# A change to a kernel

A Trainium2 kernel in raw Bass. Each change is traced through the code before it is run; then its result is given, and at the end why.

## The inputs

From the reference program:

~~~python
D_MODEL = 1024
BATCH = 1
SEQ = 256
DEPTH = 2
POOL_WINDOWS = (2, 4, 8, 16)
POOL_GROUP_DIM = D_MODEL // 8
POOL_WIDTH = POOL_GROUP_DIM * len(POOL_WINDOWS)
ATTN_HEADS = 8
ATTN_HEAD_DIM = 64
ATTN_WIDTH = ATTN_HEADS * ATTN_HEAD_DIM
DILATED_BRANCHES = ((128, 1), (512, 4), (2048, 16))
ATTN_BLOCK = 128
EVEN_IN_WIDTH = POOL_WIDTH + 3 * ATTN_WIDTH
MIX_WIDTH = POOL_WIDTH + ATTN_WIDTH
SSM_EXPAND = 2
SSM_INNER = SSM_EXPAND * D_MODEL
SSM_HEAD_DIM = 64
SSM_HEADS = SSM_INNER // SSM_HEAD_DIM
SSM_GROUPS = 8
SSM_STATE = 128
SSM_CONV = 4
SSM_CHUNK = 128
SSM_CONV_DIM = SSM_INNER + 2 * SSM_GROUPS * SSM_STATE
SSM_IN_WIDTH = SSM_INNER + SSM_CONV_DIM + SSM_HEADS
PEER_HEADS = 8
PEER_N_KEYS = 128
PEER_N_EXPERTS = PEER_N_KEYS * PEER_N_KEYS
PEER_KEY_DIM = 256
PEER_HALF = PEER_KEY_DIM // 2
PEER_TOPK = 16
PEER_TOKEN_BLOCK = 128
PEER_V_SCALE = PEER_HEADS ** -0.5
N_EVEN = (DEPTH + 1) // 2
N_ODD = DEPTH // 2
EPS = 1e-6
~~~

The reference program's inputs, by name, type and shape:

~~~text
x: float32 [1, 256, 1024]
attn_norm: float32 [2, 1024]
ffn_norm: float32 [2, 1024]
even_w_in: float32 [1, 1024, 2048]
pool_w: float32 [1, 4, 128, 128]
pool_scale: float32 [1, 512]
q_gain: float32 [1, 64]
k_gain: float32 [1, 64]
even_w_out: float32 [1, 1024, 1024]
ssm_w_in: float32 [1, 1024, 6176]
conv_w: float32 [1, 4, 4096]
conv_b: float32 [1, 4096]
dt_bias: float32 [1, 32]
a_log: float32 [1, 32]
d_skip: float32 [1, 32]
gate_gain: float32 [1, 2048]
ssm_w_out: float32 [1, 2048, 1024]
peer_w_q: float32 [2, 1024, 2048]
peer_sub_keys: float32 [2, 2, 128, 128]
peer_u: float32 [2, 16384, 1024]
peer_v: float32 [2, 16384, 1024]
~~~

## The kernel

This version passes the check below. Parts that the changes do not touch are left out, as marked.

~~~python
import math
from contextlib import ExitStack
import numpy as np
import concourse.bass as bass
from concourse import mybir
P = 128
D = 1024
KD = D // P
SEQ = 256
NBLK = SEQ // P
DEPTH = 2
POOL_WINDOWS = (2, 4, 8, 16)
NWIN = len(POOL_WINDOWS)
POOL_W = D // 8 * NWIN
HEADS, HD = 8, 64
AW = HEADS * HD
BRANCHES = ((128, 1), (512, 4), (2048, 16))
EPS = 1e-6
SH, SP_, SG, SN, TAPS = 32, 64, 8, 128, 4
SI = SH * SP_
DBUF = 2
BANKS = 2
HPG = SH // SG
GW = HPG * SP_
XBC = SI + 2 * SG * SN
XT = XBC // P
PH, NK, HALF, TOPK = 8, 128, 128, 16
M16 = 2 * PH
WHOLE = TOPK // 2
CAND = WHOLE * TOPK + TOPK - WHOLE
SLOTS = PH * TOPK
CW = 512
CH = KD * CW
NEG = -1.0e30
RING = 10
GROUP = 2
DIAGS = 2 * GROUP
BODY = TOPK
GROUPS = BODY // GROUP
STEPS = SLOTS // BODY
NWB = 2
L0_CHUNKS = 4 + 2 + 4
L1_CHUNKS = 8 + 4 + 4 + 4
CHUNKS = (L0_CHUNKS, L1_CHUNKS)
STAGED = RING // 2
LATE_CHUNK = 4
KEPT = (7, 13)
# ... lines 48 to 63 left out
HOMES = list(homes())
T_IN0 = 3
T_ATT = T_IN0 + 14
# ... lines 67 to 69 left out
T_CB = T_IN1 + 32 + 4
T_SCAN = T_CB + 6
T_YT = T_SCAN + 30
T_OUT1 = T_YT + 4
OUT_LAG = 5
T_END1 = T_OUT1 + 16 + OUT_LAG + 1
T_END = (T_END0, T_END1)
T_Q, T_PART = 3, 4
T_QUERIES = T_Q + T_PART * PH
PHASES = DEPTH * NBLK
START = [0]
for _phase in range(PHASES):
    START.append(START[-1] + T_END[_phase // NBLK] + T_QUERIES)
EARLY_HEADS = 4
T_EARLY = T_END0 + T_Q + T_PART * EARLY_HEADS - 1
QUERIED_BY = 14
ASKED_BY = (121, 126)
HALF_P = P // 2
AHEAD = RING // GROUP
SIDE_SLOTS = (
# ... lines 90 to 95 left out
FIRST_SIDE = GROUP + 2
KNOTS = [(0, T_EARLY + 1), (QUERIED_BY - 1, START[1])]
# ... lines 98 to 103 left out
ROUTE_PARTS = 4
ROUTE_LEAD, ROUTE_STEP = 20, 3
ROUTE_DUE = []
# ... lines 107 to 113 left out
C_ID, C_TRI, C_STRI, C_IOTA = 0, P, 2 * P, 3 * P
C_FOLD = C_IOTA + TOPK
C_GAIN = C_FOLD + HALF_P
C_END = C_GAIN + DEPTH * KD
# ... lines 118 to 130 left out
        before = ((lag + P >= 0) & (lag + P < w)) / w
# ... lines 132 to 134 left out
def attention_bias():
    dist = np.arange(P)[:, None] + P - np.arange(2 * P)[None, :]
    count = np.zeros((P, 2 * P))
    for window, dilation in BRANCHES:
        count += (dist >= 0) & (dist <= window) & (dist % dilation == 0)
    logs = np.where(count > 0, np.log(np.maximum(count, 1)), NEG)
    slopes = 2.0 ** (-8.0 * np.arange(1, HEADS + 1) / HEADS)
    bias = -slopes[None, :, None] * dist[:, None, :] + logs[:, None, :]
    return np.ascontiguousarray(bias.reshape(P, HEADS * 2 * P).astype(np.float32))
def build_trunk(nc, io):
    f32, u32 = mybir.dt.float32, mybir.dt.uint32
    ALU = mybir.AluOpType
    ACT = mybir.ActivationFunctionType
    AX = mybir.AxisListType.X
    ctx = ExitStack()
    with ctx:
        def sb(name, cols, dt=f32):
            return ctx.enter_context(nc.sbuf_tensor(name, [P, cols], dt))[:, :]
        def bank(name):
            return ctx.enter_context(nc.psum_tensor(name, [P, CW], f32))[:, :]
        sems = {}
        def sem(name):
            if name not in sems:
                sems[name] = ctx.enter_context(nc.semaphore(name))
            return sems[name]
        h = sb("h", NBLK * D).rearrange("p (b d) -> p b d", b=NBLK)
        hn = sb("hn", NBLK * D).rearrange("p (b d) -> p b d", b=NBLK)
# ... lines 162 to 177 left out
        gate = sb("gate", NBLK * SLOTS)
        stat = sb("stat", 128)
        norm_root = stat[:, 127:128]
        mixer_root = stat[:, 126:127]
        eA = sb("eA", SH)
        ident = cst[:, C_ID:C_ID + P]
        tri = cst[:, C_TRI:C_TRI + P]
        stri = cst[:, C_STRI:C_STRI + P]
        iota16 = cst[:, C_IOTA:C_IOTA + 16]
        folded = cst[:, C_FOLD:C_FOLD + HALF_P]
# ... lines 188 to 194 left out
        SCRATCH = 11776
        scratch = sb("scratch", SCRATCH)
        class Carve:
            def __init__(self, start=0, end=SCRATCH):
                self.at, self.end = start, end
            def __call__(self, size, pattern=None, **dims):
                part = scratch[:, self.at:self.at + size]
                self.at += size
                assert self.at <= self.end, self.at
                return part.rearrange(pattern, **dims) if pattern else part
        cut = Carve()
        qk = cut(2 * AW, "p (i c) -> p i c", i=2)
        qT_att = cut(4 * P, "p (n t) -> p n t", n=4)
        probs = cut(2 * CW, "p (n c) -> p n c", n=2)
        qk_sq = probs[:, 0]
        probsT = (cut(CW), qk[:, 0])
        mixedT = cut(NWIN * P, "p (n c) -> p n c", c=P)
        mixT = cut(8 * P, "p (k t) -> p k t", k=8)
        bias_t = cut(HEADS * 2 * P, "p (h k) -> p h k", h=HEADS)
        bands = cut(3 * NWIN * P, "p (k n c) -> p k n c", k=3, n=NWIN)
        pool_w = cut(NWIN * P, "p (n c) -> p n c", c=P)
        pool_in = cut(NBLK * AW, "p (b c) -> p b c", b=NBLK)
        v_rows = cut(NBLK * AW, "p (b c) -> p b c", b=NBLK)
        kT = cut(4 * SEQ, "p (n t) -> p n t", n=4)
        cut = Carve()
        conv_in = cut(2 * 4 * (P + TAPS - 1), "p (n j t) -> p n j t", n=2, j=4)
        cut.at = 0
        xdtw = cut(SI)
        cut.at = 0
        decay = cut(DBUF * CW, "p (n r l) -> p n r l", n=DBUF, r=HPG)
        cut.at = 2 * 4 * (P + TAPS - 1)
        xT = cut(2 * CW, "p (n c) -> p n c", n=2)
        bcT = cut(2 * SG * P, "p (g t) -> p g t", g=2 * SG)
        x_rows = cut(SI)
        y = x_rows
        b_rows = cut(SG * SN)
        xdt = cut(SI)
        dtv = cut(8 * SH, "p (n c) -> p n c", n=8)
        y_tmp = b_rows[:, 0:GW]
        y_square = b_rows[:, GW:GW + CW]
        yT = bcT
        cb = bcT[:, 0:SG]
        state = cut(SG * GW, "p (g c) -> p g c", g=SG)
        carry = cut(XT * (TAPS - 1), "p (t c) -> p t c", t=XT)
        cut = Carve()
        odd_sums = cut(D)
        cut = Carve()
        qT = cut(M16 * P, "p (m t) -> p m t", m=M16)
        squares = cut(D)
        scores = sb("scores", M16 * NK).rearrange("p (m k) -> p m k", m=M16)
        cand = sb("cand", CAND)
        onehot = sb("onehot", 2 * TOPK * TOPK)
        top_s = sb("top_s", 2 * TOPK)
        top_i = sb("top_i", 2 * TOPK, u32)
        top_if = sb("top_if", 2 * TOPK)
        best = sb("best", TOPK)
        best_pos = sb("best_pos", TOPK, u32)
        pos_hi = sb("pos_hi", TOPK, u32)
        pos_lo = sb("pos_lo", TOPK, u32)
        pos_f = sb("pos_f", 3 * TOPK)
        picked = sb("picked", 2 * TOPK)
        expd = sb("expd", TOPK)
        acc = [[bank(f"acc{rows}{half}") for half in range(2)] for rows in range(2)]
        act_banks = [bank(f"act_bank{n}") for n in range(BANKS)]
        dve_banks = [bank(f"dve_bank{n}") for n in range(BANKS)]
        def gain_rows(layer):
            return io["gains"][layer:layer + 1].to_broadcast([P, D])
        block = ctx.enter_context(nc.Block())
        class Lane:
            def __init__(self, eng, own):
                self.eng, self.own, self.count, self.seen = eng, own, {}, {}
            def start(self, instruction, name=None):
                name = name or self.own
                self.count[name] = self.count.get(name, 0) + 1
                instruction.then_inc(sem(name), 1)
                return name, self.count[name]
            def after(self, started):
                self.eng.wait_ge(sem(started[0]), started[1])
            def __call__(self, instruction, name=None):
                self.after(self.start(instruction, name))
            def tell(self, name):
                self.eng.sem_inc(sem(name), 1)
            def need(self, name):
                self.seen[name] = self.seen.get(name, 0) + 1
                self.eng.wait_ge(sem(name), self.seen[name])
        class Emptier:
            def __init__(self, eng, kind, banks):
                self.eng, self.kind, self.banks, self.n = eng, kind, banks, 0
            def take(self):
                self.eng.wait_ge(sem(self.kind + "_full"), self.n + 1)
                self.n += 1
                return self.banks[(self.n - 1) % BANKS]
        class Side:
            def __init__(self, steps):
                self.steps, self.tick = steps, 0
            def upto(self, tick):
                while self.tick <= tick:
                    self.tick = next(self.steps, math.inf)
                return self
        def head_groups(b):
            per = 4 // (b + 1)
            return [list(range(odd + 2 * at, HEADS, 2))[:per] for at in range(0, HEADS // 2, per) for odd in (0, 1)]
        def pace(phase, n):
            return float(np.interp(phase * SLOTS + n, *zip(*KNOTS)))
        def routes_due(phase, n):
            return sum(due <= phase * SLOTS + n for due in ROUTE_DUE) - 1
        def one_after_another(side):
            for phase in range(PHASES):
                yield START[phase] + 0.5
                for tick in side(*divmod(phase, NBLK)):
                    yield START[phase] + tick
        def all_routes(route):
            for phase in range(PHASES):
                for hd in range(PH):
                    for part in route(*divmod(phase, NBLK), hd):
                        yield (phase * PH + hd) * ROUTE_PARTS + part
# ... lines 311 to 345 left out
        def _(pool):
            pool.dma_start(rowc, io["rows"].to_broadcast([P, 2 * HD + 3 * SH])).then_inc(sem("rows_loaded"), 16)
            pool.wait_ge(sem("chunk_in1"), 16)
            pool.dma_start(bias_t, io["bias"].rearrange("p (h k) -> p h k", h=HEADS)).then_inc(sem("bias_loaded"), 16)
# ... lines 350 to 373 left out
        def _(pe):
# ... lines 375 to 377 left out
            def fill(kind):
                n = jobs[kind]
                if n >= BANKS:
                    pe.wait_ge(sem(kind + "_emptied"), n - BANKS + 1)
                jobs[kind] = n + 1
                return (act_banks if kind == "act" else dve_banks)[n % BANKS]
            def emptied(kind, number=None):
                pe.wait_ge(sem(kind + "_emptied"), number or jobs[kind])
# ... lines 386 to 399 left out
            def chunk_free():
                kind = HOMES[chunks[0] - 1][0]
                pe.sem_inc(sem({"ring": "staged_free", "wbuf": "chunks_free", "kept": "kept_used"}[kind]), 1)
            def chunk_used(kind):
                pe.wait_ge(sem(kind + "_full"), jobs[kind])
                chunk_free()
            def row_products(out, lhsT, w, first=True, last=True, cols=CW, tick=None, halfway=None, tiles=range(KD)):
                for k in tiles:
                    ins = pe.matmul(out[:, 0:cols], lhsT[:, k], w[:, k], start=first and k == tiles[0],
                                    stop=last and k == tiles[-1])
                    if tick is not None and k % 2 and k < tiles[-1]:
                        yield tick + k // 2 + 1
                    if halfway and k == KD // 2 - 1:
                        halfway()
                return ins
            def column_products(out, w, tick, tiles=range(CW // P)):
                for n, j in enumerate(tiles):
                    if n:
                        yield tick + n
                    for k in range(KD):
                        ins = pe.matmul(out[:, n * P:(n + 1) * P], w[:, k, j * P:(j + 1) * P], hnT[:, k],
                                        start=k == 0, stop=k == KD - 1)
                return ins
            def transposes(src, n, kind="act"):
                out = fill(kind)
                for j in range(n):
                    ins = pe.transpose(out[:, j * P:(j + 1) * P], src[:, j * P:(j + 1) * P], ident)
                ins.then_inc(sem(kind + "_full"), 1)
            def mixer0(b):
# ... lines 429 to 433 left out
                def score(heads):
                    keys = (b + 1) * P
                    out = fill("dve")
                    for j, hd in enumerate(heads):
                        off = hd % 2 * HD
                        ins = pe.matmul(out[:, j * keys:(j + 1) * keys], qT_att[off:off + HD, hd // 2],
                                        kT[off:off + HD, hd // 2, 0:keys], start=True, stop=True)
                    ins.then_inc(sem("dve_full"), 1)
                def first_scores():
                    emptied("act", qk_in)
                    score(groups[0])
                    score(groups[1])
                def other_half():
                    if b == 0:
                        pe.wait_ge(sem("chunk_in0"), 16)
# ... lines 449 to 483 left out
                def probs_transposes(i):
                    lane.need("probs_ready")
                    transposes(probs[:, i % 2], 4)
                    return jobs["act"]
                def mixed(i, transposed):
                    emptied("act", transposed)
                    out = fill("act")
                    for j, hd in enumerate(groups[i]):
                        off = hd % 2 * HD
                        for k in range(b + 1):
                            tile = j * (b + 1) + k
                            ins = pe.matmul(out[off:off + HD, j * P:(j + 1) * P],
                                            v_rows[:, k, hd * HD:(hd + 1) * HD],
                                            probsT[i % 2][:, tile * P:(tile + 1) * P], start=k == 0, stop=k == b)
                    ins.then_inc(sem("act_full"), 1)
                if b == 0:
                    done = [probs_transposes(0)]
                    emptied("dve", pooled)
                    w_out, out = [next_chunk()], [fill("dve")]
                    yield from row_products(out[0], mixT, w_out[0], last=False, tiles=range(NWIN))
                    done.append(probs_transposes(1))
                    for i in range(2):
                        mixed(i, done[i])
                    w_out.append(next_chunk())
                    out.append(fill("dve"))
                    yield from row_products(out[1], mixT, w_out[1], last=False, tiles=range(NWIN))
                    emptied("act")
                    for n in range(2):
                        ins = yield from row_products(out[n], mixT, w_out[n], first=False, tiles=range(NWIN, KD))
                        ins.then_inc(sem("dve_full"), 1)
                    pe.wait_ge(sem("dve_full"), jobs["dve"])
                    pe.sem_inc(sem("staged_free"), 2)
                    return
                for i in range(len(groups)):
                    yield T_ATT + 3 * i + 4
# ... lines 519 to 533 left out
            def mixer1(b):
                yield 1
                lane.need("hn_ready")
                for half in range(2):
                    transposes(hn[:, b, half * CW:(half + 1) * CW], 4, "dve")
                yield T_IN1 - 2
                emptied("dve")
# ... lines 541 to 544 left out
                for c in range(8):
                    at = T_IN1 + 4 * c
                    yield at
                    if c == 1:
                        lane.need("da_ready")
                        out = fill("dve")
                        pe.matmul(out[:, 0:SH], tri, dtv[:, 1], start=True, stop=True)
                        pe.matmul(out[:, SH:2 * SH], stri, dtv[:, 1], start=True, stop=True
                                  ).then_inc(sem("dve_full"), 1)
                    if c >= 2:
                        lane.need("conv_ready")
                        d = c - 2
                        transposes(xT[:, d % 2] if d < 4 else
                                   bcT[:, (d - 4) * 4:(d - 3) * 4].rearrange("p g t -> p (g t)"), 4)
                    w = next_chunk()
                    out = fill("act")
                    ins = yield from column_products(out, w, at)
                    ins.then_inc(sem("act_full"), 1)
                    chunk_used("act")
                yield T_CB
                lane.need("bc_ready")
                for half in range(2):
                    out = fill("dve")
                    for j in range(4):
                        g = half * 4 + j
                        ins = pe.matmul(out[:, j * P:(j + 1) * P], bcT[:, g], bcT[:, SG + g], start=True, stop=True)
                    ins.then_inc(sem("dve_full"), 1)
                    yield T_CB + 1
                if b + 1 < NBLK:
                    lane.need("xdtw_ready")
                    for half in range(4):
                        yield T_CB + 2 + half
                        out = fill("act")
                        for j in range(2):
                            g = half * 2 + j
                            ins = pe.matmul(out[:, j * GW:(j + 1) * GW], b_rows[:, g * SN:(g + 1) * SN],
                                            xdtw[:, g * GW:(g + 1) * GW], start=True, stop=True)
                        ins.then_inc(sem("act_full"), 1)
                    pe.wait_ge(sem("act_full"), jobs["act"])
                    pe.sem_inc(sem("xdtw_taken"), 1)
                def decays(g):
                    out = fill("dve")
                    for r in range(HPG):
                        head = g * HPG + r
                        ins = pe.matmul(out[:, r * P:(r + 1) * P], dtv[:, 1, head:head + 1].to_broadcast([P, P]),
                                        tri, start=True, stop=True)
                    ins.then_inc(sem("dve_full"), 1)
                def group_out(g):
                    lane.need("weights_ready")
                    out = fill("dve")
                    for r in range(HPG):
                        head = g * HPG + r
                        ins = pe.matmul(out[:, r * SP_:(r + 1) * SP_], decay[:, g % DBUF, r],
                                        xdt[:, head * SP_:(head + 1) * SP_], start=True, stop=True)
                    if b:
                        ins = pe.matmul(out[:, GW:2 * GW], bcT[:, SG + g], state[:, g], start=True, stop=True)
                    ins.then_inc(sem("dve_full"), 1)
                for g in range(SG + 1):
                    yield T_SCAN + 3 * g
                    if g < SG:
                        decays(g)
                        if g % 2 == 0:
                            w = next_chunk()
                            out_z = fill("act")
                    for part in range(2):
                        yield T_SCAN + 3 * g + 1 + part
                        if part == 0 and g:
                            group_out(g - 1)
                        if g < SG:
                            for k in range(4 * (g % 2) + 2 * part, 4 * (g % 2) + 2 * part + 2):
                                ins = pe.matmul(out_z, hnT[:, k], w[:, k], start=k == 0, stop=k == KD - 1)
                    if g < SG and g % 2:
                        ins.then_inc(sem("act_full"), 1)
                        chunk_used("act")
                for c in range(4):
                    if c % 2 == 0:
                        yield T_YT + c
                        if c == 0:
                            lane.need("y_ready")
                    transposes(y[:, c * CW:(c + 1) * CW], 4, "dve")
                yTk = yT.rearrange("p (half k) t -> p half k t", half=2)
                for n in range(2):
                    for half in range(2):
# ... lines 628 to 635 left out
                        if half:
                            ins.then_inc(sem("dve_full"), 1)
                            chunk_used("dve")
                        else:
                            lane(ins)
                            chunk_free()
            def queries(layer, b, base):
                yield base + 1
                for half in range(2):
                    lane.need("hn_ready")
                    transposes(hn[:, b, half * CW:(half + 1) * CW], 4)
                for hd in range(PH):
                    at = base + T_Q + T_PART * hd
# ... lines 649 to 663 left out
                    for i in range(2):
                        ins = pe.matmul(out[:, i * NK:(i + 1) * NK], qT[:, 2 * hd + i], keysT[:, layer, i],
                                        start=True, stop=True)
                    ins.then_inc(sem("act_full"), 1)
            def side(layer, b):
                yield from (mixer1 if layer else mixer0)(b)
                yield from queries(layer, b, T_END[layer])
            def sum_pair(g, q, start=False, stop=False):
                pe.wait_ge(sem("diag_ready"), g * GROUPS + (q + 1))
                last = [None, None]
# ... lines 674 to 685 left out
            def experts(phase, beside):
                first = phase * STEPS * GROUPS
                for n in range(SLOTS + GROUP):
                    if n == GROUP and phase:
                        pe.wait_ge(sem("acc_read"), phase)
                        pe.wait_ge(sem("odd_copied"), phase)
                    if n >= GROUP and n % GROUP == GROUP - 1:
                        at = n // GROUP - 1
                        sum_pair((first + at) // GROUPS, at % GROUPS, start=at == 0, stop=at == SLOTS // GROUP - 1)
                    if n < SLOTS:
                        beside.upto(pace(phase, n))
# ... lines 697 to 704 left out
        def _(act):
            lane = Lane(act, "act_own")
            banks_in = Emptier(act, "act", act_banks)
            def f(out, in_, func, name=None, **more):
                lane(act.activation(out, in_, func, **more), name)
            def empty(out, func=ACT.Copy, pattern=None, cols=CW, scale=1.0, **dims):
                src = banks_in.take()[:, 0:cols]
                f(out, src.rearrange(pattern, **dims) if pattern else src, func, "act_emptied", scale=scale)
            def mixer0(b):
                yield T_IN0 + 12
# ... lines 715 to 718 left out
                def exp_scores(i):
                    lane.need("scores_biased")
                    f(probs[:, i % 2], probs[:, i % 2], ACT.Exp)
                    lane.tell("scores_exp")
                def take_mixed(heads):
                    off, n = heads[0] % 2 * HD, len(heads)
                    first = NWIN + heads[0] // 2
                    src = banks_in.take()[off:off + HD, 0:n * P].rearrange("p (k t) -> p k t", k=n)
                    f(mixT[off:off + HD, first:first + n], src, ACT.Copy, "act_emptied")
                groups = head_groups(b)
                yield T_ATT + 1
                exp_scores(0)
                if b == 0:
# ... lines 732 to 737 left out
                    for heads in groups:
                        take_mixed(heads)
                    return
                yield T_IN0 + 16
                empty(v_rows[:, b], scale=mixer_root)
# ... lines 743 to 752 left out
            def mixer1(b):
                yield T_IN1 - 1
                lane.need("dt_abs")
                f(dtv[:, 6], dtv[:, 2], ACT.Exp, scale=-1.0)
                f(dtv[:, 6], dtv[:, 6], ACT.Ln, bias=1.0)
                lane.tell("dt_log")
                def silu(d):
                    act.wait_ge(sem("conv_done"), 8 * b + d + 1)
                    if d < 4:
                        f(xT[:, d % 2], xT[:, d % 2], ACT.Silu)
                    else:
                        f(bcT[:, (d - 4) * 4:(d - 3) * 4].rearrange("p g t -> p (g t)"), xT[:, d % 2], ACT.Silu)
                    lane.tell("conv_ready" if d < 6 else "c_ready")
                for c in range(8):
                    yield T_IN1 + 4 * c + 4
                    src = banks_in.take()
                    f(conv_in[:, c % 2, :, TAPS - 1:], src.rearrange("p (j t) -> p j t", j=4), ACT.Copy)
                    for j in range(4):
                        t = 4 * c + j
                        started = lane.start(act.activation(
                            xT[:, c % 2, j * P:(j + 1) * P], src[:, j * P:(j + 1) * P], ACT.Identity,
                            bias=conv_b[:, t:t + 1], scale=taps[:, t, TAPS - 1:TAPS]), "act_emptied" if j == 3 else None)
                    lane.after(started)
                    lane.tell("conv_loaded")
                    if 1 <= c < 7:
                        d = c - 1
                        empty(x_rows[:, d * CW:(d + 1) * CW] if d < 4 else b_rows[:, (d - 4) * CW:(d - 3) * CW])
                    yield T_IN1 + 4 * c + 7
                    silu(c)
                    if c == 1:
                        lane.need("sums_ready")
                        f(dtv[:, 5:7].rearrange("p n c -> p (n c)"), dtv[:, 3:5].rearrange("p n c -> p (n c)"), ACT.Exp)
                        lane.tell("decay_factors")
                lane.tell("bc_ready")
                if b + 1 < NBLK:
                    for half in range(4):
                        yield T_CB + 2 + half
                        empty(state[:, 2 * half:2 * half + 2], pattern="p (g c) -> p g c", g=2)
                for g in range(SG):
                    yield T_SCAN + 3 * g + 2
                    lane.need("decay_args")
                    f(decay[:, g % DBUF], decay[:, g % DBUF], ACT.Exp)
                    lane.tell("decay_exp")
                    if g % 2:
                        c = g // 2
                        yield T_SCAN + 3 * g + 3
                        if c >= 2:
                            act.wait_ge(sem("z_used"), 4 * b + c - 1)
                        empty(xT[:, c % 2], ACT.Silu)
                        lane.tell("z_ready")
            def queries(layer, b, base):
                yield base + 2
                for n in range(2):
                    empty(hnT[:, 4 * n:4 * n + 4], pattern="p (k t) -> p k t", k=4)
                if layer == 0 and b == NBLK - 1:
                    act.dma_start(gains, gain_rows(1)).then_inc(sem("gain_loaded1"), 16)
                for hd in range(PH):
                    at = base + T_Q + T_PART * hd
                    yield at + 2
                    empty(qT[:, 2 * hd:2 * hd + 2], pattern="p (m t) -> p m t", cols=2 * P, m=2)
                    yield at + 3
                    if hd == 0:
                        lane.need("root_ready")
                    if layer or b:
                        lane.need("scores_taken")
                    f(scores[:, 2 * hd:2 * hd + 2], banks_in.take()[:, 0:2 * NK].rearrange("p (m k) -> p m k", m=2),
                      ACT.Copy, "act_emptied", scale=norm_root)
                    lane.tell("scores_ready")
            def side(layer, b):
                yield from (mixer1 if layer else mixer0)(b)
                yield from queries(layer, b, T_END[layer])
            def route(layer, b, hd):
                yield 2
                lane.need("best_ready")
                f(expd, expd, ACT.Exp)
                lane.tell("best_exp")
            def take_gelu(g, q):
                cols = slice(q * GROUP, (q + 1) * GROUP)
                act.wait_ge(sem("dot_done"), g * BODY + (q + 1) * GROUP)
                act.activation(acts[:, cols], dots[:, cols], ACT.Gelu).then_inc(sem("gelu_done"), 1)
            def make_diagonals(g, q):
                act.wait_ge(sem("coef_done"), g * GROUPS + (q + 1))
                for rows in range(2):
                    act.wait_ge(sem(f"pairs_summed{rows}"), g * GROUPS + (q + 1 + AHEAD - DIAGS // GROUP))
                for s in range(GROUP):
                    ins = act.activation(diag[:, (q * GROUP + s) % DIAGS], folded, ACT.Copy,
                                         scale=coefs[:, q * GROUP + s:q * GROUP + s + 1])
                ins.then_inc(sem("diag_ready"), 1)
            def copy_odd(phase):
                for rows in range(2):
                    act.wait_ge(sem(f"pairs_summed{rows}"), (phase + 1) * STEPS * GROUPS + AHEAD)
                for half in range(2):
                    for rows in range(2):
                        part = slice(rows * HALF_P, (rows + 1) * HALF_P)
                        home = slice((1 - rows) * HALF_P, (2 - rows) * HALF_P)
                        started = lane.start(act.activation(odd_sums[part, half * CW:(half + 1) * CW],
                                                            acc[rows][half][home], ACT.Copy))
                lane.after(started)
                lane.tell("odd_copied")
            def experts(phase, beside, routes):
                first = phase * STEPS
                for n in range(SLOTS):
# ... lines 855 to 860 left out
                    if n % GROUP == GROUP - 1:
                        make_diagonals(g, q)
                    if n == GROUP - 1 and phase:
                        copy_odd(phase - 1)
            act.wait_ge(sem("consts_loaded"), 16)
# ... lines 866 to 873 left out
        def _(dve):
            lane = Lane(dve, "dve_own")
            banks_in = Emptier(dve, "dve", dve_banks)
            def tt(out, in0, in1, op=ALU.mult, name=None):
                lane(dve.tensor_tensor(out, in0, in1, op), name)
            def ts(out, in0, s1, s2, op0, op1=None, name=None):
                more = () if op1 is None else (op1,)
                lane(dve.tensor_scalar(out, in0, s1, s2, op0, *more), name)
            def stt(out, in0, scalar, in1, op0, op1, name=None):
                lane(dve.scalar_tensor_tensor(out, in0, scalar, in1, op0, op1), name)
            def add_to_stream(b, n, src, name):
                part = h[:, b, n * CW:(n + 1) * CW]
                tt(part, part, src, ALU.add, name)
            def inverse_root(n):
                v, r, t = stat[:, 0:n], stat[:, 32:32 + n], stat[:, 48:48 + n]
                ts(t.bitcast(u32), v.bitcast(u32), 1, None, ALU.logical_shift_right)
                ts(r.bitcast(u32), t.bitcast(u32), -1.0, float(0x5F3759DF), ALU.mult, ALU.add)
                for _ in range(3):
                    stt(t, r, -0.5, r, ALU.mult, ALU.mult)
                    tt(t, t, v)
                    stt(r, t, 1.5, r, ALU.add, ALU.mult)
            def square_sum(b, out):
                lane(dve.tensor_tensor_reduce(out=out, in0=h[:, b], in1=h[:, b], scale=1.0, scalar=0.0,
                                              op0=ALU.mult, op1=ALU.add, accum_out=stat[:, 0:1]))
            def row_root():
                ts(stat[:, 0:1], stat[:, 0:1], 1.0 / D, EPS, ALU.mult, ALU.add)
                inverse_root(1)
            def mean_square(b, out):
                square_sum(b, out)
                row_root()
            def take_transposed(layer):
                dve.wait_ge(sem("consts_loaded"), 16)
                for n in range(2):
                    part = slice(4 * n, 4 * n + 4)
                    tt(hnT[:, part], banks_in.take().rearrange("p (k t) -> p k t", k=4),
                       mixer_gain[:, layer, part].unsqueeze(2).to_broadcast([P, 4, P]), name="dve_emptied")
            def with_gain(layer, b, half):
                if half == 0:
                    dve.wait_ge(sem(f"gain_loaded{layer}"), 16)
                part = slice(half * CW, (half + 1) * CW)
                tt(hn[:, b, part], h[:, b, part], gains[:, part])
                lane.tell("hn_ready")
            def mixer0(b):
# ... lines 917 to 943 left out
                def pool_out():
                    dve.wait_ge(sem("cols_loaded"), 16)
                    tt(mixT[:, 0:NWIN], banks_in.take().rearrange("p (n t) -> p n t", n=NWIN),
                       pool_scale.unsqueeze(2).to_broadcast([P, NWIN, P]), name="dve_emptied")
                def bias_scores(i):
                    if i >= 2:
                        lane.need("probs_taken")
                    out = banks_in.take()
                    for j, hd in enumerate(groups[i]):
                        cols = slice(j * keys, (j + 1) * keys)
                        stt(probs[:, i % 2, cols], out[:, cols], HD ** -0.5, bias_t[:, hd, 2 * P - keys:],
                            ALU.mult, ALU.add, "dve_emptied" if hd == groups[i][-1] else None)
                    part = probs[:, i % 2].rearrange("p (j k) -> p j k", k=keys)
                    n = len(groups[i])
                    top = stat[:, 64:64 + n]
                    lane(dve.reduce_max(top, part, AX))
                    tt(part, part, top.unsqueeze(2).to_broadcast([P, n, keys]), ALU.subtract)
                    lane.tell("scores_biased")
                yield T_ATT
                bias_scores(0)
                for i, group in enumerate(groups):
# ... lines 965 to 973 left out
                    n = len(group)
                    total = stat[:, 68:68 + n]
                    part = probs[:, i % 2].rearrange("p (j k) -> p j k", k=keys)
                    lane(dve.reduce_sum(total, part, AX))
                    lane(dve.reciprocal(total, total))
                    tt(part, part, total.unsqueeze(2).to_broadcast([P, n, keys]))
                    lane.tell("probs_ready")
                yield T_ATT + 14
                for n in range(2):
                    lane.need("probs_taken")
                for n in range(2):
                    yield T_OUT0 + 4 * n + 4
                    add_to_stream(b, n, banks_in.take(), "dve_emptied")
                    if n == 0:
                        with_gain(0, b, n)
            def mixer1(b):
                mean_square(b, hn[:, b])
                yield 0.6
                ts(hn[:, b], h[:, b], stat[:, 32:33], None, ALU.mult)
                lane.tell("hn_ready")
                yield 2
                take_transposed(1)
                yield T_IN1 - 1
                tt(dtv[:, 0], banks_in.take()[:, 0:SH], dt_bias, ALU.add, "dve_emptied")
                stt(dtv[:, 2], dtv[:, 0], -1.0, dtv[:, 0], ALU.mult, ALU.max)
                lane.tell("dt_abs")
                yield T_IN1
                lane.need("dt_log")
                stt(dtv[:, 0], dtv[:, 0], 0.0, dtv[:, 6], ALU.max, ALU.add)
                stt(dtv[:, 1], dtv[:, 0], -1.0, eA, ALU.mult, ALU.mult)
                lane.tell("da_ready")
                for c in range(8):
                    yield T_IN1 + 4 * c + 5
                    lane.need("conv_loaded")
                    tiles = conv_in[:, c % 2]
                    tails = carry[:, 4 * c:4 * c + 4]
                    if b:
                        lane(dve.tensor_copy(tiles[:, :, 0:TAPS - 1], tails))
                    else:
                        lane(dve.memset(tiles[:, :, 0:TAPS - 1], 0.0))
                        lane(dve.tensor_copy(tails, tiles[:, :, P:]))
                    if c == 1:
                        lane(dve.tensor_copy(dtv[:, 3:5].rearrange("p n c -> p (n c)"), banks_in.take()[:, 0:2 * SH]),
                             "dve_emptied")
                        lane.tell("sums_ready")
                    for pair in range(2):
                        for tap in range(TAPS - 1):
                            for j in (2 * pair, 2 * pair + 1):
                                t = 4 * c + j
                                out = xT[:, c % 2, j * P:(j + 1) * P]
                                if tap:
                                    lane.after((done[0], done[1] - 1))
                                done = lane.start(dve.scalar_tensor_tensor(
                                    out, tiles[:, j, tap:tap + P], taps[:, t, tap:tap + 1], out, ALU.mult, ALU.add))
                        lane.after(done)
                        if pair == 0:
                            yield T_IN1 + 4 * c + 6
                    lane.tell("conv_done")
                by_head = "p (h e) -> p h e"
                step = dtv[:, 0].unsqueeze(2).to_broadcast([P, SH, SP_])
                yield T_CB - 2
                tt(xdt.rearrange(by_head, h=SH), x_rows.rearrange(by_head, h=SH), step)
                yield T_CB - 1
                lane.need("decay_factors")
                if b + 1 < NBLK:
                    lane.need("c_ready")
                    lane.need("c_ready")
                    tt(xdtw.rearrange(by_head, h=SH), xdt.rearrange(by_head, h=SH),
                       dtv[:, 6].unsqueeze(2).to_broadcast([P, SH, SP_]))
                    lane.tell("xdtw_ready")
                for half in range(2):
                    yield T_CB + 1 + half
                    tt(cb[:, 4 * half:4 * half + 4], banks_in.take().rearrange("p (g l) -> p g l", g=4),
                       tri.unsqueeze(1).to_broadcast([P, 4, P]), name="dve_emptied")
                yield T_CB + 5
                if b + 1 < NBLK:
                    lane.need("xdtw_taken")
                tt(y.rearrange(by_head, h=SH), x_rows.rearrange(by_head, h=SH),
                   d_skip.unsqueeze(2).to_broadcast([P, SH, SP_]))
                def decay_args(g):
                    out = banks_in.take()
                    for r in range(HPG):
                        head = g * HPG + r
                        done = lane.start(dve.tensor_scalar(
                            decay[:, g % DBUF, r], out[:, r * P:(r + 1) * P], dtv[:, 3, head:head + 1], 0.0,
                            ALU.subtract, ALU.min), "dve_emptied" if r == HPG - 1 else None)
                    lane.after(done)
                    lane.tell("decay_args")
                def group_out(g):
                    out = banks_in.take()
                    part = y[:, g * GW:(g + 1) * GW]
                    if b:
                        tt(y_tmp.rearrange(by_head, h=HPG), out[:, GW:2 * GW].rearrange(by_head, h=HPG),
                           dtv[:, 5, g * HPG:(g + 1) * HPG].unsqueeze(2).to_broadcast([P, HPG, SP_]))
                        tt(part, part, y_tmp, ALU.add)
                    tt(part, part, out[:, 0:GW], ALU.add, "dve_emptied")
                def gate_and_square(c):
                    lane.need("z_ready")
                    part = y[:, c * CW:(c + 1) * CW]
                    tt(part, part, xT[:, c % 2])
                    lane.tell("z_used")
                    tt(y_square, part, part)
                    lane(dve.reduce_sum(stat[:, 2 * c:2 * c + 2], y_square.rearrange("p (g c) -> p g c", g=2), AX))
                for g in range(SG + 1):
                    if g < SG:
                        yield T_SCAN + 3 * g + 1
                        decay_args(g)
                    if g:
                        yield T_SCAN + 3 * g + 2
                        group_out(g - 1)
                    yield T_SCAN + 3 * g + 3
                    if g < SG:
                        lane.need("decay_exp")
                        tt(decay[:, g % DBUF], decay[:, g % DBUF], cb[:, g:g + 1].to_broadcast([P, HPG, P]))
                        lane.tell("weights_ready")
                    if g and g % 2 == 0:
                        gate_and_square(g // 2 - 1)
                yield T_SCAN + 28
                ts(stat[:, 0:SG], stat[:, 0:SG], 1.0 / GW, EPS, ALU.mult, ALU.add)
                inverse_root(SG)
                grouped = y.rearrange("p (g c) -> p g c", g=SG)
                for half in range(2):
                    yield T_SCAN + 28 + half
                    part = slice(half * SG // 2, (half + 1) * SG // 2)
                    scale = stat[:, 32:32 + SG][:, part]
                    tt(grouped[:, part], grouped[:, part], scale.unsqueeze(2).to_broadcast([P, SG // 2, GW]))
                lane.tell("y_ready")
                for c in range(4):
                    yield T_YT + 1 + c // 2 * 2
                    tt(yT[:, 4 * c:4 * c + 4], banks_in.take().rearrange("p (k t) -> p k t", k=4),
                       gate_gain[:, 4 * c:4 * c + 4].unsqueeze(2).to_broadcast([P, 4, P]), name="dve_emptied")
                for n in range(2):
                    yield T_OUT1 + 8 * n + 8 + OUT_LAG
                    add_to_stream(b, n, banks_in.take(), "dve_emptied")
            def top16(*rows):
                steps = [
                    lambda src, values, places: dve.max(values[:, 0:8], src),
                    lambda src, values, places: dve.max_index(places[:, 0:8], values[:, 0:8], src),
                    lambda src, values, places: dve.match_replace(src, values[:, 0:8], src, NEG),
                    lambda src, values, places: dve.max(values[:, 8:16], src),
                    lambda src, values, places: dve.max_index(places[:, 8:16], values[:, 8:16], src),
                ]
                started = [None] * len(rows)
                for step in steps:
                    for n, row in enumerate(rows):
                        if started[n]:
                            lane.after(started[n])
                        started[n] = lane.start(step(*row))
                lane.after(started[-1])
            def prepare(layer, b, base):
                yield base
                for half in range(layer ^ 1, 2):
                    with_gain(layer, b, half)
                mean_square(b, squares)
                lane(dve.tensor_copy(norm_root, stat[:, 32:33]))
                yield base + T_Q + 1
                lane.need("hn_transposed")
                ts(hn[:, b], hn[:, b], norm_root, None, ALU.mult)
                lane.tell("root_ready")
            def route(layer, b, hd):
                def candidates(hd):
                    first, second = top_s[:, 0:TOPK], top_s[:, TOPK:]
                    grid = cand[:, 0:WHOLE * TOPK].rearrange("p (a b) -> p a b", a=WHOLE)
                    lane.start(dve.tensor_tensor(grid, first[:, 0:WHOLE].unsqueeze(2).to_broadcast([P, WHOLE, TOPK]),
                                                 second.unsqueeze(1).to_broadcast([P, WHOLE, TOPK]), ALU.add))
                    ts(cand[:, WHOLE * TOPK:], first[:, WHOLE:], second[:, 0:1], None, ALU.add)
                    top16((cand, best, best_pos))
                def expert_numbers(hd):
                    row, place, beyond = (pos_f[:, n * TOPK:(n + 1) * TOPK] for n in range(3))
                    key = top_if.rearrange("p (i a) -> p i a", i=2)
                    started = [lane.start(dve.tensor_scalar(pos_hi, best_pos, 4, None, ALU.logical_shift_right)),
                               lane.start(dve.tensor_scalar(pos_lo, best_pos, 15, None, ALU.bitwise_and)),
                               lane.start(dve.tensor_copy(top_if, top_i))]
                    lane.after(started[0])
                    lane.start(dve.tensor_copy(row, pos_hi))
                    lane.after(started[1])
                    lane(dve.tensor_copy(place, pos_lo))
                    stt(beyond, row, float(WHOLE), place, ALU.is_ge, ALU.mult)
                    lane.start(dve.tensor_tensor(row, row, beyond, ALU.add))
                    tt(place, place, beyond, ALU.subtract)
                    hot = onehot.rearrange("p (i s a) -> p i s a", i=2, s=TOPK)
                    flat = onehot.rearrange("p (n a) -> p n a", a=TOPK)
                    tt(flat, pos_f[:, 0:2 * TOPK].unsqueeze(2).to_broadcast([P, 2 * TOPK, TOPK]),
                       iota16.unsqueeze(1).to_broadcast([P, 2 * TOPK, TOPK]), ALU.is_equal)
                    tt(hot, hot, key.unsqueeze(2).to_broadcast([P, 2, TOPK, TOPK]))
                    lane(dve.reduce_sum(picked, flat, AX))
                    stt(row, picked[:, 0:TOPK], float(NK), picked[:, TOPK:], ALU.mult, ALU.add)
                    at = b * SLOTS + hd * TOPK
                    lane(dve.tensor_copy(idx[:, at:at + TOPK], row))
# ... lines 1163 to 1169 left out
                candidates(hd)
                ts(expd, best, best[:, 0:1], None, ALU.subtract)
                lane.tell("best_ready")
                yield 2
                expert_numbers(hd)
                yield 3
                lane.need("best_exp")
                total = stat[:, 72:73]
                lane(dve.reduce_sum(total, expd, AX))
                lane(dve.reciprocal(total, total))
                ts(gate[:, b * SLOTS + hd * TOPK:b * SLOTS + (hd + 1) * TOPK], expd, total, None, ALU.mult)
            def side(layer, b):
                yield from (mixer1 if layer else mixer0)(b)
                yield from prepare(layer, b, T_END[layer])
            def dot(phase, g, n):
                at = g * BODY + n
                slot = at % RING
                dve.wait_ge(sem(f"rows_in{slot}"), 16 * (at // RING + 1))
                dve.tensor_tensor_reduce(out=ring[:, slot, 0:D], in0=ring[:, slot, 0:D], in1=hn[:, phase % NBLK],
                                         scale=1.0, scalar=0.0, op0=ALU.mult, op1=ALU.add,
                                         accum_out=dots[:, n:n + 1]).then_inc(sem("dot_done"), 1)
            def coefficients(phase, g, q):
                dve.wait_ge(sem("gelu_done"), g * GROUPS + (q + 1))
                cols = slice(q * GROUP, (q + 1) * GROUP)
                at = g * BODY + (q * GROUP - phase // NBLK * NBLK * SLOTS)
                dve.tensor_tensor(coefs[:, cols], acts[:, cols], gate[:, bass.ds(at, GROUP)],
                                  ALU.mult).then_inc(sem("coef_done"), 1)
            def all_summed(phase):
                for rows in range(2):
                    dve.wait_ge(sem(f"pairs_summed{rows}"), (phase + 1) * STEPS * GROUPS + AHEAD)
            def add_even(phase):
                all_summed(phase)
                for half in range(2):
                    for rows in range(2):
                        part = slice(rows * HALF_P, (rows + 1) * HALF_P)
                        out = h[part, phase % NBLK, half * CW:(half + 1) * CW]
                        started = lane.start(dve.tensor_tensor(out, out, acc[rows][half][part], ALU.add))
                lane.after(started)
                lane.tell("acc_read")
            def add_odd(phase):
                lane.need("odd_copied")
                tt(h[:, phase % NBLK], h[:, phase % NBLK], odd_sums, ALU.add)
            def add_last(phase):
                add_even(phase)
                for half in range(2):
                    for rows in range(2):
                        part = slice(rows * HALF_P, (rows + 1) * HALF_P)
                        home = slice((1 - rows) * HALF_P, (2 - rows) * HALF_P)
                        out = h[part, phase % NBLK, half * CW:(half + 1) * CW]
                        started = lane.start(dve.tensor_tensor(out, out, acc[rows][half][home], ALU.add))
                lane.after(started)
# ... lines 1221 to 1244 left out
def chunked(w):
    k, n = w.shape
    w = w.reshape(k // D, KD, P, n // CW, CW)
    return w.transpose(3, 0, 2, 1, 4).reshape(-1, P, CH)
def tiles_last(v):
    return v.reshape(-1, P).T
def kernel(**inputs):
# ... lines 1252 to 1281 left out
    io = {k[3:]: nc.dram_tensor(k, v.shape, mybir.dt.from_np(v.dtype), kind="ExternalInput").ap()
          for k, v in arrays.items()}
    io["out"] = nc.dram_tensor("out", (SEQ, D), mybir.dt.float32, kind="ExternalOutput").ap()
# ... lines 1285 to 1288 left out
~~~

## The check

Each version is built for the chip and then run in the instruction-level simulator with its race detector on. The run must end, and the outputs must be finite and agree with the reference within bounds. A version can fail by a data race, a semaphore race, a deadlock, NaN or inf, wrong values, a read of memory that it has not written, or a refusal by the build. The simulator fills memory that was never written with NaN and refuses most reads of bytes that still belong to an earlier tile.

## Change 1, to the kernel above

~~~diff
--- before.py
+++ after.py
@@ -232,10 +232,12 @@
         dtv = cut(8 * SH, "p (n c) -> p n c", n=8)
         y_tmp = b_rows[:, 0:GW]
         y_square = b_rows[:, GW:GW + CW]
+        act_square = b_rows[:, GW + CW:GW + CW + GW]
         yT = bcT
         cb = bcT[:, 0:SG]
         state = cut(SG * GW, "p (g c) -> p g c", g=SG)
         carry = cut(XT * (TAPS - 1), "p (t c) -> p t c", t=XT)
+        shut = cut(P)
         cut = Carve()
         odd_sums = cut(D)
         cut = Carve()
@@ -583,11 +585,15 @@
                     pe.wait_ge(sem("act_full"), jobs["act"])
                     pe.sem_inc(sem("xdtw_taken"), 1)
                 def decays(g):
+                    if g == 0:
+                        lane.need("shut_ready")
                     out = fill("dve")
+                    pe.matmul(out.rearrange("p (r l) -> p r l", r=HPG), shut,
+                              stri.unsqueeze(1).to_broadcast([P, HPG, P]), start=True, stop=False)
                     for r in range(HPG):
                         head = g * HPG + r
                         ins = pe.matmul(out[:, r * P:(r + 1) * P], dtv[:, 1, head:head + 1].to_broadcast([P, P]),
-                                        tri, start=True, stop=True)
+                                        tri, start=False, stop=r == HPG - 1)
                     ins.then_inc(sem("dve_full"), 1)
                 def group_out(g):
                     lane.need("weights_ready")
@@ -793,6 +799,14 @@
                     lane.need("decay_args")
                     f(decay[:, g % DBUF], decay[:, g % DBUF], ACT.Exp)
                     lane.tell("decay_exp")
+                    if g % 2 and g > 1:
+                        c = g // 2 - 1
+                        lane.need("gated")
+                        for n in (2 * c, 2 * c + 1):
+                            started = lane.start(act.activation(act_square, y[:, n * GW:(n + 1) * GW], ACT.Square,
+                                                                accum_out=stat[:, n:n + 1]))
+                            lane.after(started)
+                        lane.tell("squares_summed")
                     if g % 2:
                         c = g // 2
                         yield T_SCAN + 3 * g + 3
@@ -1029,6 +1043,8 @@
                         if pair == 0:
                             yield T_IN1 + 4 * c + 6
                     lane.tell("conv_done")
+                ts(shut, ident, NEG, None, ALU.mult)
+                lane.tell("shut_ready")
                 by_head = "p (h e) -> p h e"
                 step = dtv[:, 0].unsqueeze(2).to_broadcast([P, SH, SP_])
                 yield T_CB - 2
@@ -1051,13 +1067,9 @@
                 tt(y.rearrange(by_head, h=SH), x_rows.rearrange(by_head, h=SH),
                    d_skip.unsqueeze(2).to_broadcast([P, SH, SP_]))
                 def decay_args(g):
-                    out = banks_in.take()
-                    for r in range(HPG):
-                        head = g * HPG + r
-                        done = lane.start(dve.tensor_scalar(
-                            decay[:, g % DBUF, r], out[:, r * P:(r + 1) * P], dtv[:, 3, head:head + 1], 0.0,
-                            ALU.subtract, ALU.min), "dve_emptied" if r == HPG - 1 else None)
-                    lane.after(done)
+                    tt(decay[:, g % DBUF], banks_in.take().rearrange("p (r l) -> p r l", r=HPG),
+                       dtv[:, 3, g * HPG:(g + 1) * HPG].unsqueeze(2).to_broadcast([P, HPG, P]),
+                       ALU.subtract, "dve_emptied")
                     lane.tell("decay_args")
                 def group_out(g):
                     out = banks_in.take()
@@ -1072,6 +1084,9 @@
                     part = y[:, c * CW:(c + 1) * CW]
                     tt(part, part, xT[:, c % 2])
                     lane.tell("z_used")
+                    if c < 3:
+                        lane.tell("gated")
+                        return
                     tt(y_square, part, part)
                     lane(dve.reduce_sum(stat[:, 2 * c:2 * c + 2], y_square.rearrange("p (g c) -> p g c", g=2), AX))
                 for g in range(SG + 1):
@@ -1089,6 +1104,8 @@
                     if g and g % 2 == 0:
                         gate_and_square(g // 2 - 1)
                 yield T_SCAN + 28
+                for c in range(3):
+                    lane.need("squares_summed")
                 ts(stat[:, 0:SG], stat[:, 0:SG], 1.0 / GW, EPS, ALU.mult, ALU.add)
                 inverse_root(SG)
                 grouped = y.rearrange("p (g c) -> p g c", g=SG)
~~~

### Trace

1. The diff, in order.
 - Carve: `act_square` is `b_rows[:, 768:1024]`; `shut` is a new 128-column piece after `carry`.
 - PE `decays`: waits on `shut_ready` at g=0, adds a 512-column mask matmul, and turns the four head matmuls into accumulating ones.
 - ACT scan: for g=3,5,7 waits on `gated`, makes two Square activations with `accum_out` in `stat`, and tells `squares_summed`.
 - DVE after the convolutions: writes `shut` and tells `shut_ready`.
 - `decay_args`: four clamping tensor_scalars become one subtract.
 - `gate_and_square`: for c<3 tells `gated` and returns.
 - After the scan, DVE waits three times on `squares_summed`.

2. Space in `scratch`, in columns. `conv_in` is 2·4·131=1048, `xT` ends at 2072, `bcT` at 4120, `x_rows` at 6168, `b_rows` at 7192, `xdt` at 9240, `dtv` at 9496, `state` at 11544, `carry` at 11640 and `shut` at 11768. The assert allows 11776, so 8 columns remain. `scratch` itself does not grow.

3. What shares the bytes of `shut`, 11640..11768? In the layer 0 carve, the pieces before `kT` end at 10752 and `kT` ends at 11776, so `shut` lies over `kT`. Its last readers are the score matmuls of layer 0, b=1. DVE takes those score banks, and runs all of `mixer0` and `prepare`, before it reaches layer 1. The new write is ordered behind them. `odd_sums`, `qT` and `squares` end by column 3072, far below. For b=1 of layer 1, `shut` is written again while PE read it in b=0. DVE took the bank of `decays(7)` after its `dve_full`, which sits on that group's last matmul, and matmuls complete in order. No reader is left.

4. Who fills `shut` before PE reads it? `ts(shut, ident, NEG, None, ALU.mult)` runs through `lane(...)`, which waits for completion, and `lane.tell("shut_ready")` follows. `ident` is covered by `consts_loaded` in `take_transposed`. PE needs counts 1 and 2 for b=0 and b=1; DVE tells once per b. DVE issues it after conv c=7, at tick T_IN1+34, and nothing before it needs `decays`, which starts at T_SCAN=T_CB+6. No cycle arises.

5. Does the mask land on the right triangle? Matmul is `lhsT.T @ rhs`, so out[m,n] = NEG·stri[m,n]. `stri` is defined in lines left out, but its use fixes it: `dtv[:,4]` is stri.T @ da, and its exp, `dtv[:,6]`, weights `xdtw` for the chunk-end state, which requires stri[k,i]=1 for k>i. Likewise tri[k,i]=1 for k≤i. The head matmul gives cs[l] on each row s. After the subtract, decay[s,l] is cs[l]-cs[s] for l≥s, and about -1e30 for s>l. `cb` keeps s≤l through `tri`. The masked half therefore becomes exp(-1e30)=0 and is multiplied by 0.

6. Is the removed `min` with 0 missed? Its job was the half s>l, where cs[l]-cs[s] is positive and exp could overflow. That half now holds -1e30. For l≥s the difference is at most 0 apart from rounding, since da is a nonpositive quantity in a decay. Off-diagonal `shut` entries are -0, which add nothing. No inf or NaN source appears.

7. PSUM bits. The mask matmul has `start=True` over 4·128=512 fp32 columns, exactly one bank, all 128 partitions: it clears and then sets every bit. Heads r=0..3 write columns 0:128, 128:256, 256:384, 384:512 with `start=False`, so each adds. The PSUM page of the Trainium skill says a matmul without first_mm accumulates where the bit is set, and that last_mm has no observable effect. `stop` only on r=3 is therefore harmless on the chip. The moving operand is a step-0 broadcast of 512 elements from SBUF, within the limit. The `then_inc` stays on the final matmul.

8. The new subtract. `tt(..., ALU.subtract, "dve_emptied")` matches the order `(out, in0, in1, op, name)`. One input is PSUM [128,4,128], the other is `dtv[:,3,4g:4g+4]` broadcast to the same shape. One PSUM input is legal. The increment of `dve_emptied` is still one per bank. `decay[:, g%2]` was last read by `group_out(g-2)`, whose bank DVE took at tick 3(g-1)+2, before tick 3g+1. The slot is free.

9. Could ACT and DVE block each other over `gated`? For c=0, DVE gates in its loop trip g=2 (tick offset 9) after `z_ready`, told by ACT in g=1 at offset 6. ACT asks at g=3, offset 11, after `decay_args(3)`, which DVE issued after that gating. The middle trip, c=1, gates at trip 4 and is asked for at g=5; the last, c=2, gates at trip 6 and is asked for at g=7. Each request is already met by then, and `decay_exp` is told first. Tells: c=0,1,2; needs: g=3,5,7. DVE's three needs of `squares_summed` match three tells. Trip g=8 gates c=3 with z from g=7, which ACT sends after its last squares. DVE waits there, and ACT waits on nothing from trip 8.

10. Are the bytes that ACT squares final? For c, n is 2c and 2c+1, that is y columns 512c..512c+511. `group_out(2c+1)` completed in trip 2c+2 before `tt(part, part, xT...)`, which completed before `gated`. Later `group_out` calls write higher columns. The scaling of `grouped` follows all `squares_summed`. Reads and writes stay apart.

11. `act_square` at `b_rows` columns 768:1024: `y_tmp` uses 0:256 and `y_square` 256:768, so no overlap. In b=0 PE reads all of `b_rows` for the state matmuls. PE waits for `act_full` before `xdtw_taken`, DVE needs that before y, and `gated` carries the order to ACT. In b=1 PE does not read it for states. ACT's two squares are each followed by `lane.after`, closing the overwrite on its own queue too.

12. `stat` columns 0..5 come from ACT, 6:8 from DVE through `stat[:, 2*c:2*c+2]` with c=3. Each n covers GW=256 columns, the same grouping as the old reduce. DVE's earlier reads of column 0, in `row_root`, completed before `hn_ready`. The printed `route` uses column 72, softmax scratch is 64 up, and roots are 32 and 48 up. Column 0 is rewritten only by the next mean square, after the scan in the same generator. ScalarE's accumulator sums fp32 results along the free dimension, as its page in the Trainium skill says. It does not spell out the reset between instructions, so that stays a small residue.

13. Weighing: every count matches, the carve fits by 8 columns, and mask and bits agree. The riskiest new access is ACT's read of y with its write into `b_rows`, closed by `lane.need("gated")` behind DVE's completed gating and `xdtw_taken`. The accumulated PSUM mask comes next, closed by the full-bank `start=True`. The forecast is a pass.

Verdict before the run: it passes the check (chance of passing: 84 in 100).

### Result

The version passed the check. It also gave the right result on a Trainium2 chip.

## Why change 1 passed

A near version produced NaN or inf:

~~~text
NonfiniteError: dt.float32@scratch_set:[[11776, 128], [1, 512]]_acted has 702 nonfinite elements, 1.0711669921875%
~~~

From that version to this one:

~~~diff
--- before.py
+++ after.py
@@ -238,4 +238,5 @@
         state = cut(SG * GW, "p (g c) -> p g c", g=SG)
         carry = cut(XT * (TAPS - 1), "p (t c) -> p t c", t=XT)
+        shut = cut(P)
         cut = Carve()
         odd_sums = cut(D)
@@ -585,9 +586,13 @@
                     pe.sem_inc(sem("xdtw_taken"), 1)
                 def decays(g):
+                    if g == 0:
+                        lane.need("shut_ready")
                     out = fill("dve")
+                    pe.matmul(out.rearrange("p (r l) -> p r l", r=HPG), shut,
+                              stri.unsqueeze(1).to_broadcast([P, HPG, P]), start=True, stop=False)
                     for r in range(HPG):
                         head = g * HPG + r
                         ins = pe.matmul(out[:, r * P:(r + 1) * P], dtv[:, 1, head:head + 1].to_broadcast([P, P]),
-                                        tri, start=True, stop=True)
+                                        tri, start=False, stop=r == HPG - 1)
                     ins.then_inc(sem("dve_full"), 1)
                 def group_out(g):
@@ -1039,4 +1044,6 @@
                             yield T_IN1 + 4 * c + 6
                     lane.tell("conv_done")
+                ts(shut, ident, NEG, None, ALU.mult)
+                lane.tell("shut_ready")
                 by_head = "p (h e) -> p h e"
                 step = dtv[:, 0].unsqueeze(2).to_broadcast([P, SH, SP_])
@@ -1093,6 +1100,5 @@
                     if g < SG:
                         lane.need("decay_exp")
-                        stt(decay[:, g % DBUF], decay[:, g % DBUF], 1.0, cb[:, g:g + 1].to_broadcast([P, HPG, P]),
-                            ALU.min, ALU.mult)
+                        tt(decay[:, g % DBUF], decay[:, g % DBUF], cb[:, g:g + 1].to_broadcast([P, HPG, P]))
                         lane.tell("weights_ready")
                     if g and g % 2 == 0:
~~~

The riskiest point is removing `ALU.subtract, ALU.min` with its 0.0. Without that clamp, the half with s > l holds cs[l]-cs[s], which is positive, and ScalarE's `ACT.Exp` can overflow on it. Here `pe.matmul(..., shut, stri..., start=True, stop=False)` first puts -1e30 in that half of the full 512-column bank. The four head matmuls with `start=False` then add onto it, so the exponential gives 0 there. The PSUM page supplies the rule: a matmul without first_mm accumulates where the bit is set.

The near version had no `shut` and clamped only after the exponential, with `ALU.min, ALU.mult` against 1.0. By then an overflowed value had already been written. The message reports 702 nonfinite elements in a [128, 512] view of `scratch` with no printed offset. 702 of 65536 is the printed 1.071 %. That view is likely `decay[:, 0]` as written by the Exp; the message names no instruction. A min could still have turned inf into 1.0, but the check refuses inf on the way.

`lane.need("shut_ready")` makes the mask valid before its first use. `gated` and `squares_summed` order ACT's squares on both sides.

The trace in hindsight. The forecast was right. Steps 5 to 7 decided it: mask orientation, the missing `min`, and the accumulation bits. Step 12 is false in "Column 0 is rewritten only by the next mean square": `ts(stat[:, 0:SG], stat[:, 0:SG], 1.0 / GW, ...)` rewrites it first, behind the three `squares_summed` waits, so no harm follows. The recounted carve (11768 of 11776), the trips of `gated` and the three tells all hold. Step 5 inferred `stri` from its use, since its definition is left out; the correct result supports that. Step 12's doubt over the accumulator's reset between instructions is settled for these activations by the right result in the simulator and on the chip.

To carry over. When a clamp before an exponential is removed or moved, check that the discarded half still cannot overflow in the exponential, for example because it is made very negative before it. If a mask matmul does this, check its triangle, its full-bank `start=True` and the `start=False` on the matmuls that follow.
